# A change to a kernel

A Trainium2 kernel in raw Bass. Each change is traced through the code before it is run; then its result is given, and at the end why.

## The inputs

From the reference program:

~~~python
D_MODEL = 1024
BATCH = 1
SEQ = 256
DEPTH = 1
HEAD_DIM = 64
N_HEADS_FOX = 8
N_HEADS_MOBA = 8
FOX_WIDTH = N_HEADS_FOX * HEAD_DIM
MOBA_WIDTH = N_HEADS_MOBA * HEAD_DIM
MIX_WIDTH = FOX_WIDTH + MOBA_WIDTH
IN_WIDTH = 3 * FOX_WIDTH + 3 * MOBA_WIDTH + N_HEADS_FOX
Q_BLOCK = 128
MOBA_BLOCK = 256
MOBA_TOPK = 3
MOBA_Q_CHUNK = 64
NUM_BUCKETS = 32
MAX_DISTANCE = 128
N_EXPERTS = 32
TOP_K = 4
D_EXPERT = D_MODEL
SWIGLU_LIMIT = 7.0
SWIGLU_ALPHA = 1.702
EXPERT_ROW_BLOCK = 128
RMS_EPS = 1e-6
DEPTH_2 = 2
GRID_W = 64
A_HEADS = 8
A_KV_HEADS = 2
A_GROUPS = A_HEADS // A_KV_HEADS
ROPE_THETA = 10000.0
POOL_WINDOWS = (2, 4, 8, 16)
POOL_GROUP = 128
POOL_WIDTH = POOL_GROUP * len(POOL_WINDOWS)
C_HEADS = 8
NA_ROWS = 8
NA_COLS = 16
A_Q = A_HEADS * HEAD_DIM
A_KV = A_KV_HEADS * HEAD_DIM
C_W = C_HEADS * HEAD_DIM
N_BRANCH = 3
BRANCH_WIDTH = 512
IN_WIDTHS = (A_Q, A_KV, A_KV, POOL_WIDTH, C_W, C_W, C_W, N_BRANCH * D_MODEL)
D_IN = sum(IN_WIDTHS)
D_FF = 2816
CONV_W = 3
def setup_inputs(seed=0):
    out = dict(first_inputs(seed))
    for name, value in second_inputs(seed + 1).items():
        if name != "x":
            out[name + "_2"] = value
    return out
def setup_inputs(seed=0):
    import zlib
    import numpy as np
    out = dict(_drawn_inputs(seed))
    spreads = {}
    factors = {'g_post_ffn': 2.857,
     'b_gate_up': 8.0,
     'b_down': 8.0,
     'qk_norm_q_2': 5.612,
     'qk_norm_k_2': 5.384,
     'conv_b_2': 5.023}
    for name, (base, spread) in spreads.items():
        noise = np.random.default_rng([zlib.crc32(name.encode()), seed]).standard_normal(out[name].shape)
        drawn = base * np.exp(spread * noise) if base else spread * noise
        out[name] = jnp.asarray(drawn.astype(out[name].dtype))
    for name, factor in factors.items():
        out[name] = (out[name] * factor).astype(out[name].dtype)
    return out
~~~

## The kernel

This version passes the check below. Parts that the changes do not touch are left out, as marked.

~~~python
import math
import concourse.bass as bass
import numpy as np
from concourse import mybir
from contextlib import ExitStack
F32 = mybir.dt.float32
F32R = mybir.dt.float32r
I32 = mybir.dt.int32
U32 = mybir.dt.uint32
ALU = mybir.AluOpType
ACT = mybir.ActivationFunctionType
AX_X = mybir.AxisListType.X
P = 128
T = 256
TT = T // P
D = 1024
KC = D // P
UNIT = 2048
HEADS, DH = 8, 64
# ... lines 20 to 26 left out
RING = 6
RING_L = 3
HALVES = 2
MOE_UNITS = 12
STAGED = 6
AHEAD_UNTIL = 28
EXPERTS, TOPK = 32, 4
CAP = 64
# ... lines 35 to 40 left out
GRID_W, GRID_H = 64, T // 64
# ... lines 42 to 46 left out
FT = D_FF // P
# ... lines 48 to 51 left out
COLUMNS = 220
# ... lines 53 to 57 left out
def shape_tables():
    parts = {}
# ... lines 60 to 71 left out
    bands = []
# ... lines 73 to 90 left out
    parts["numbers"] = np.tile(np.arange(T), (P, 1))
    parts["fold"] = np.tile(np.eye(EXPERTS), (P // EXPERTS, 1))
# ... lines 93 to 117 left out
def halves_slots():
# ... lines 119 to 122 left out
    slots, owner, holds = {}, {}, {}
    for l in range(LAYERS):
        for u in SPLIT:
            slot = slot_of(l, u)
# ... lines 127 to 137 stand in the diff
        held_by[u] = of_slot[-1] if of_slot else None
        of_slot.append(u)
        turns[u] = len(of_slot)
    return order, slots, turns, held_by
# ... lines 142 to 144 left out
    def bank(self, name):
        if self.at % 8 == self.held:
            self.at += 1
        b = self.at % 8
        self.at += 1
        self.jobs[name] = [b, self.uses[b], 0]
        self.uses[b] += 1
    def tile(self, name):
        self.bank(name)
        self.tiles += 1
        self.jobs[name][2] = self.tiles
# ... lines 156 to 159 left out
    def attention(self, s, after_scores, after=None):
        for tt in range(TT):
# ... lines 162 to 168 left out
IN1 = [f"{n}{i}" for n in ("qa", "ka", "va", "qb", "kb", "vb") for i in range(2)]
# ... lines 170 to 185 left out
def plan_first():
    p = Plan()
    p.tile("cond")
    def ada_units(r, n):
        if f"ada{r}" not in p.jobs:
            p.bank(f"ada{r}")
        for k in range(n):
            p.unit(f"ada{r}")
# ... lines 194 to 211 stand in the diff
    project(IN1[2:6])
    p.attention("a", lambda: project(IN1[6:]))
    def two_modulations():
        ada_units(1, KC)
        ada_units(2, KC // 2)
        p.held = p.jobs["ada2"][0]
        ada_rows(1)
# ... lines 219 to 233 left out
def plan_layer():
# ... lines 235 to 239 left out
    def project_wide(names):
        for n in names:
            parts = [n + part for part in "ab"]
# ... lines 243 to 293 left out
        self.engine, self.semaphore, self.base, self.n = engine, semaphore, 0, 0
# ... lines 295 to 299 left out
        self.before, self.per_turn = (self.base + self.n if i is not None else 0), per_turn
# ... lines 301 to 304 left out
def build(nc, x_in, c_in, w_ada, b_ada, g_pre_mix, g_post_mix, w_in, b_forget, rel_bias, w_out, g_pre_ffn,
# ... lines 306 to 309 left out
    JF, JL = first.jobs, layer.jobs
    N_UNITS, N_TILES = layer.units, layer.tiles
    with ExitStack() as ctx:
        def sb(name, width, dt=F32, parts=P):
            return ctx.enter_context(nc.sbuf_tensor(name, [parts, width], dt))
        def sem(name):
            return ctx.enter_context(nc.semaphore(name))
# ... lines 317 to 323 left out
        with nc.sbuf_tensor("ring_low", [P, MOE_UNITS * UNIT], F32R) as ring_r:
            pass
        ring = sb("ring", MOE_UNITS * UNIT)
        with nc.sbuf_tensor("hT_hi", [P, KC * T], F32R) as hT_hi_t:
            pass
        hT_t = sb("hT", KC * T)
        hT = hT_t[:, :].rearrange("p (k t) -> p k t", k=KC)
# ... lines 331 to 336 stand in the diff
            pass
        with nc.sbuf_tensor("gated_lo_rest", [P, 12 * T], F32R) as gated_lo_rest_t:
            pass
        mixT_t = sb("mixT", 12 * T)
        mixT = mixT_t[:, :].rearrange("p (c t) -> p c t", c=12)
        with nc.sbuf_tensor("qkv_low", [P, 6 * 1024], F32R) as qkv_r:
            pass
        qkv = sb("qkv", 6 * 1024)
        with nc.sbuf_tensor("consts_low", [P, shape_table.shape[1]], F32R) as consts_r:
            pass
        consts = sb("consts", shape_table.shape[1])
        side = sb("side", 2048)
# ... lines 349 to 352 left out
        def const(name, parts=slice(0, P)):
            a, n = table_at[name]
            return consts[parts, a:a + n]
        def scratch(at, n):
            return ring[:, RING * UNIT + at:RING * UNIT + at + n]
        used = [0]
        def little(n):
            a = used[0]
            used[0] += n
            return small[:, a:a + n]
        def by_tile(a):
            return a.rearrange("p (t e) -> p t e", t=TT)
        ident, ones = const("ident"), const("ones")
        causal, bands = by_tile(const("causal")), const("bands").rearrange("p (s g t) -> p s g t", s=TT, g=4)
        eps, meansq, root, rstd, halves = little(1), little(TT), little(TT), little(TT), little(4)
        top, negtop, total, scale = (little(TT * HEADS) for _ in range(4))
# ... lines 369 to 374 left out
        modrows = [probs_t[:, 2048:2560], qkv[:, 0:512], qkv[:, 512:1024]]
        tables = scratch(4096, 4096).rearrange("p (t h k) -> p t h k", t=TT, h=HEADS)
        turned = scratch(8192, HEADS * (T + P)).rearrange("p (h q) -> p h q", h=HEADS)
        gpre_m, gpost_m, gpre_f, gpost_f = (scratch(1024 * i, 1024) for i in range(4))
        gate_m, gain_f, shift_f, gate_f = gpost_m, gpre_f, gpre_m, mixT_t[:, 2048:3072]
        hT1_hi, mix_lo = (gated_lo_rest_t[:, 0:KC * T].rearrange("p (k t) -> p k t", k=KC) for _ in range(2))
        bands_from, bands_n = table_at["bands"]
        hT1_lo = consts_r[:, bands_from:bands_from + bands_n].rearrange("p (k t) -> p k t", k=KC)
# ... lines 383 to 395 stand in the diff
        with nc.sbuf_tensor("pick_low", [P, KC * EXPERTS], F32R) as pick_r:
            pass
        wrt = sb("wrt", KC * EXPERTS)[:, :].rearrange("p (k e) -> p k e", k=KC)
        brt, logits = little(EXPERTS), by_tile(little(TT * EXPERTS))
        best, bestf, gate4 = (by_tile(little(TT * n)) for n in (8, 8, TOPK))
        gsum = little(TT)
        gates_te, chosen, place = (by_tile(little(TT * EXPERTS)) for _ in range(3))
        nblk, ends, starts = (little(1)[0:EXPERTS, :] for _ in range(3))
        blkpos = by_tile(little(TT * (BLOCKS + 1)))
# ... lines 405 to 443 left out
        slots = numbers[:, 0:CAP]
# ... lines 445 to 464 left out
        def gated_lo(c, n=None):
            part, at_ = (low_1, c) if c < FT - 12 else (low_2, c - (FT - 12))
# ... lines 467 to 478 left out
        columns, next_columns = sb("columns", COLUMNS), sb("next_columns", COLUMNS)
# ... lines 480 to 487 left out
        neighbours = nc.dram_tensor("neighbours", (LAYERS, P, TT, HEADS, T), F32, kind="Internal").ap()
        banks = [ctx.enter_context(nc.psum_tensor(f"bank{b}", [P, 512], F32)) for b in range(8)]
        consts_in, bada_in, gpre_in, small_in, x_in_sem = sem("consts_in"), sem("bada_in"), sem("gpre_in"), sem("small_in"), sem("x_in")
        columns_in, forget_in = sem("columns_in"), sem("forget_in")
# ... lines 492 to 498 stand in the diff
        bands_in, pick_ready = sem("bands_in"), sem("pick_ready")
        landed_l = [sem(f"landed_l{s}") for s in range(RING_L)]
        high_done, low_done, hT_high = (sem(n) for n in ("high_done", "low_done", "hT_high"))
        unit_done, tile_done = sem("unit_done"), sem("tile_done")
        unit_done_l, tile_done_l = sem("unit_done_l"), sem("tile_done_l")
        bank_free = [sem(f"bank_free{b}") for b in range(8)]
        bank_free_l = [sem(f"bank_free_l{b}") for b in range(8)]
        dve_own, act_own, pool_own = sem("dve_own"), sem("act_own"), sem("pool_own")
        negmax_ready, exp_done, prob_ready = (sem(n) for n in ("negmax_ready", "exp_done", "prob_ready"))
        squares, means, roots = sem("squares"), sem("means"), sem("roots")
        h_ready, fox_ready, scan_in, log_in = sem("h_ready"), sem("fox_ready"), sem("scan_in"), sem("log_in")
        table_out, rpb_out, table_in, x_mid = sem("table_out"), sem("rpb_out"), sem("table_in"), sem("x_mid")
        gates_in, gates_exp, route_ready = sem("gates_in"), sem("gates_exp"), sem("route_ready")
        bias_in = sem("bias_in")
        moe_used = [sem(f"moe_used{s}") for s in range(MOE_UNITS)]
        sel_ready, gathered, xrow_ready, xg_turned, xg_ready = (sem(n) for n in ("sel_ready", "gathered", "xrow_ready", "xg_turned", "xg_ready"))
        begins_ready, in_slot_ready, slots_filled, slots_ready, sums_clear = (
            sem(n) for n in ("begins_ready", "in_slot_ready", "slots_filled", "slots_ready", "sums_clear"))
        bias_high, bias_ready, y_high = sem("bias_high"), sem("bias_ready"), sem("y_high")
        clamped, sig_ready, act_ready, act_turned, actT_ready = (sem(n) for n in ("clamped", "sig_ready", "act_ready", "act_turned", "actT_ready"))
        y_ready, moe_done, tile_rows = sem("y_ready"), sem("moe_done"), sem("tile_rows")
        layer_in, params_in, gpost_in = sem("layer_in"), sem("params_in"), sem("gpost_in")
        bias_l_in, bias_masked = sem("bias_l_in"), sem("bias_masked")
        mixed_high, mixed_low, summed, low_copied, gated = (
            sem(n) for n in ("mixed_high", "mixed_low", "summed", "low_copied", "gated"))
        merged_sum, merged_high, hT_chunk = sem("merged_sum"), sem("merged_high"), sem("hT_chunk")
        qk_means, rope_ready, branch_ready, gated_ready = sem("qk_means"), sem("rope_ready"), sem("branch_ready"), sem("gated_ready")
        conv_in, conv_ready, gelu_ready = sem("conv_in"), sem("conv_ready"), sem("gelu_ready")
        out_done, cond_in, bdown_in, neighbours_out = (sem(n) for n in ("out_done", "cond_in", "bdown_in", "neighbours_out"))
# ... lines 528 to 543 left out
        def emptied(name):
            return bank_free[JF[name][0]], JF[name][1] + 1
        def emptied_l(name, l):
            b, use, _ = JL[name]
# ... lines 548 to 554 left out
        def unit_at(slot):
            return ring[:, slot * UNIT:(slot + 1) * UNIT]
# ... lines 557 to 559 left out
            return low_done, l * len(SPLIT) + (SPLIT.index(u) + 1)
        def split_halves(u, l):
            return halves_of[half_slot[l, u]]
        def first_landed(u):
# ... lines 564 to 574 stand in the diff
        def _(sp):
            w_in_v = w_in[0].rearrange("(k p) n -> p k n", p=P)
            w_out_v = w_out[0].rearrange("(k p) n -> p k n", p=P)
            sources = [w_ada[0, P * k:P * k + P, 0:UNIT] for k in range(KC)]
            sources += [w_in_v[:, :, 256 * u:256 * u + 256] for u in range(len(IN1))]
            sources += [w_ada[0, P * k:P * k + P, UNIT:2 * UNIT] for k in range(KC)]
            ada2 = [w_ada[0, P * k:P * k + P, 2 * UNIT:3 * UNIT] for k in range(KC)]
            out_sources = [w_out_v[:, 2 * u:2 * u + 2, :] for u in range(OUT_UNITS)]
            sources += ada2[:KC // 2] + out_sources[:2] + ada2[KC // 2:] + out_sources[2:]
            for u in first_order:
# ... lines 585 to 587 left out
                if first_held[u] is not None:
                    sp.wait_ge(unit_done, first_held[u] + 1)
                elif u == 26:
                    sp.wait_ge(unit_done, KC + len(IN1))
# ... lines 592 to 597 left out
                sp.dma_start(shape, source).then_inc(landed[first_slot[u]], 16)
# ... lines 599 to 602 left out
            def load_unit(e, u):
                if u < KC:
                    sp.dma_start(unit_at(u), hidden_rows(e)[:, u, :]).then_inc(landed_moe[u], 16)
                else:
                    wdn = w_down[0, bass.ds(e, 1)].rearrange("e (v p c) n -> (e p) v (c n)", p=P, c=2)
                    sp.dma_start(unit_at(u), wdn[:, u - KC, :]).then_inc(landed_moe[u], 16)
# ... lines 609 to 617 left out
                    load_staged(e, u)
            sp.wait_ge(*full("bturn7"))
            for u in (0, 1):
                load_staged(1, u)
# ... lines 622 to 637 stand in the diff
            for u in (6, 7):
                load_unit(0, u)
            sp.wait_ge(*full("logits4"))
            load_staged(1, 2)
            sp.wait_ge(*emptied("list"))
# ... lines 643 to 685 left out
        def _(pe):
            seen = Seen()
# ... lines 688 to 695 left out
            def take(name):
                b, use, _ = (JF if state["l"] is None else JL)[name]
                bank_emptied(b, use)
                return banks[b]
            def read(*names):
                jobs, last = JF if state["l"] is None else JL, {}
                for n in names:
                    b, use, _ = jobs[n]
                    last[b] = max(use + 1, last.get(b, 0))
                for b, times in last.items():
                    bank_emptied(b, times)
            def tile(last):
                last.then_inc(tile_done if state["l"] is None else tile_done_l, 1)
            def next_unit():
                u = state["unit"]
                state["unit"] += 1
                if state["l"] is None:
                    pe.wait_ge(*first_landed(u))
# ... lines 714 to 716 left out
            def used(last):
                last.then_inc(unit_done if state["l"] is None else unit_done_l, 1)
            def turn_tile(prefix, tt, shifted=()):
                if shifted:
                    read(*shifted)
                else:
                    pe.wait_ge(h_ready, seen(h_ready))
                for g in range(2):
                    b = take(f"{prefix}{2 * tt + g}")
                    for kk in range(4):
                        c = (4 * g + kk) * P
                        last = pe.transpose(b[:, kk * P:kk * P + P], htok[:, tt, c:c + P], ident)
                    tile(last)
            def next_halves(k):
                state["unit"] += 1
                return unit_halves(k, state["unit"] - 1)
            def unit_halves(k, u):
                if state["l"] is None:
                    pe.wait_ge(low_first, SPLIT_1.index(u) + 1)
                else:
                    pe.wait_ge(*low_half_done(u, state["l"]))
                return [a.rearrange("p (k n) -> p k n", k=k)
# ... lines 739 to 747 stand in the diff
                for i in range(2):
                    for k in range(KC):
                        last = split_product(b[:, i * T:i * T + T], [a[:, k, i * P:i * P + P] for a in w_halves],
                                             [a[:, k, :] for a in hT_halves()], k == 0, k == KC - 1)
                used(last)
            def split_project(name):
                b, w_halves = take(name), next_halves(KC)
# ... lines 755 to 757 left out
            def split_project_tile(b, w_halves, tt, groups=()):
                for k in range(KC):
                    if groups and k % 4 < 3:
                        pe.wait_ge(hT_chunk, seen(hT_chunk))
# ... lines 762 to 766 left out
            def wide_project_T(name):
                w_high, w_low = next_halves(KC)
                for i, part in enumerate("ab"):
                    b = take(name + part)
                    rows = slice(i * P, i * P + P)
                    for k in range(KC):
                        pe.matmul(b[:, :].rearrange("p (h t) -> p h t", h=2), w_high[:, k, rows], hT_both[:, :, k, :],
                                  start=(k == 0), stop=False, skip_group_check=True)
                        last = pe.matmul(b[:, T:2 * T], w_low[:, k, rows], hT_hi[:, k, :], start=False, stop=(k == KC - 1),
                                         skip_group_check=True)
# ... lines 777 to 789 left out
            def split_rows_by_tile(bs, rows, units, await_rows, chunks):
                w_halves = {}
# ... lines 792 to 806 left out
            def split_rows_product(name, rows, chunks, await_rows, by_tile=0):
                bs = [take(f"{name}{j}") for j in range(4)]
                for u in range(chunks // 2):
# ... lines 810 to 813 left out
                    w_halves = next_halves(2)
# ... lines 815 to 839 left out
            def values(s, value):
                for tt in range(TT):
                    pe.wait_ge(prob_ready, seen(prob_ready))
# ... lines 843 to 854 left out
                for p in range(PAIRS):
# ... lines 856 to 858 left out
                    for c in range(TT):
                        for h in pair:
                            o = DH * (h % 2)
                            if causal_only:
                                last = pe.matmul(b[o:o + DH, c * P:T], value(h, c), turned[:, h, c * T:c * T + T - c * P],
                                                 start=(c == 0), stop=(c == TT - 1), skip_group_check=True)
                            else:
                                last = pe.matmul(b[o:o + DH, 0:T], value(h, c), turned_l[:, h, c, :], start=(c == 0),
                                                 stop=(c == TT - 1))
# ... lines 868 to 874 stand in the diff
                    take(f"ada{r}")
                    for j in range(4):
                        pe.matmul(b[32 * j:32 * j + 32, :], pick12[:, 4 * r + j, :], bada, start=True, stop=False)
                for k in ks:
                    weights = first_unit(next_unit())
                    for j in range(4):
                        last = pe.matmul(b[32 * j:32 * j + 32, :], condrep[:, k, :],
                                         weights[:, 512 * j:512 * j + 512], start=False, stop=(k == KC - 1))
                    used(last)
            def ada_rows(r):
                read(f"ada{r}")
# ... lines 886 to 914 stand in the diff
                    last = pe.matmul(b[o:o + DH, 0:T], wfdup[:, k, :], hT[:, k, :], start=(k == 0), stop=(k == KC - 1))
            tile(last)
            project_set(IN1[2:6])
            read(*IN1[0:6])
# ... lines 919 to 1092 left out
            for l in range(LAYERS):
# ... lines 1094 to 1136 left out
                for u in range(6):
                    bs, w_halves = [take(f"branch{u}{i}") for i in range(2)], next_halves(4)
# ... lines 1139 to 1166 left out
        def _(dve):
            own, seen = Chain(dve, dve_own), Seen()
            state = dict(l=None)
            def await_full(name):
                dve.wait_ge(*(full(name) if state["l"] is None else full_l(name, state["l"])))
            def await_own(name):
                dve.wait_ge(*(emptied(name) if state["l"] is None else emptied_l(name, state["l"])))
            def leave(last, name):
                job, free = (JF, bank_free) if state["l"] is None else (JL, bank_free_l)
                last.then_inc(free[job[name][0]], 1)
            def bank(name):
                return banks[(JF if state["l"] is None else JL)[name][0]]
# ... lines 1179 to 1191 left out
            def normalise(between=lambda: None):
                for tt in range(TT):
# ... lines 1194 to 1197 left out
                    dve.tensor_tensor(probs[:, tt, :, 0:n], probs[:, tt, :, 0:n],
                                      scale[:, r].unsqueeze(2).broadcast_to([P, HEADS, n]), ALU.mult).then_inc(prob_ready, 1)
                    if tt == 0:
                        between()
            def row_scale():
                dve.wait_ge(roots, seen(roots))
                own(dve.reciprocal(rstd, root))
# ... lines 1205 to 1207 left out
            def weighted(tt, sources, gate, done):
                for half in range(2):
                    columns_ = slice(512 * half, 512 * half + 512)
                    dve.wait_ge(squares, seen(squares))
                    if half == 1:
                        dve.tensor_tensor(meansq[:, tt:tt + 1], halves[:, 2 * tt:2 * tt + 1],
                                          halves[:, 2 * tt + 1:2 * tt + 2], ALU.add).then_inc(means, 1)
                    done(dve.tensor_tensor(htok[:, tt, columns_], sources[half], gate[:, columns_], ALU.mult), half)
            def tile_rstd(tt):
                dve.wait_ge(roots, seen(roots))
                own(dve.reciprocal(rstd[:, tt:tt + 1], root[:, tt:tt + 1]))
            def layer_rows(prefix, tt, gate):
                if tt == 0:
                    dve.wait_ge(tile_rows, seen(tile_rows))
                else:
                    await_full(f"{prefix}3")
                names = [f"{prefix}{2 * tt + half}" for half in range(2)]
                weighted(tt, [bank(n)[:, :] for n in names], gate, lambda last, half: leave(last, names[half]))
            def layer_scaled(prefix, tt, signal):
                tile_rstd(tt)
                await_own(f"{prefix}{2 * tt + 1}")
                scaled(tt).then_inc(signal, 1)
            dve.memset(eps, EPS)
            dve.memset(zeros, 0.0)
            dve.memset(wfdup, 0.0)
# ... lines 1233 to 1240 stand in the diff
                ada_rows(r, 0, takes)
            def ada_rows(r, first_row, takes):
                for j, what in enumerate(takes, first_row):
                    n, half = f"mod{4 * r + j}", slice(512 * (j % 2), 512 * (j % 2) + 512)
                    await_full(n)
                    leave(what(bank(n)[:, :], half), n)
            def shift(to):
                return lambda row, half: dve.tensor_copy(to[:, half], row)
            def gain(to, g):
                return lambda row, half: dve.scalar_tensor_tensor(out=to[:, half], in0=row, scalar=1.0,
# ... lines 1251 to 1300 stand in the diff
                last = dve.tensor_copy(wfdup[:, :, group], wf)
            last.then_inc(forget_in, 1)
            first_low(2, 3)
            await_full("forget")
            leave(dve.tensor_scalar(fz, bank("forget")[0:FOX_ROWS, 0:T], bforget[0:FOX_ROWS, :], None, ALU.add),
                  "forget")
            await_own("forget")
            dve.scalar_tensor_tensor(out=fa, in0=fz, scalar=-1.0, in1=fz, op0=ALU.mult, op1=ALU.max)\
# ... lines 1309 to 1527 left out
            for l in range(LAYERS):
# ... lines 1529 to 1624 left out
                for u in range(BRANCH_UNITS):
                    for i in range(2):
                        n, c = f"branch{u}{i}", 4 * (u % 2) + 2 * i
                        await_full(n)
                        part = gates[u // 2][:, c:c + 2, :]
# ... lines 1630 to 1669 left out
        def _(act):
            own, seen = Chain(act, act_own), Seen()
            state = dict(l=None)
            def await_full(name):
                act.wait_ge(*(full(name) if state["l"] is None else full_l(name, state["l"])))
            def bank(name):
                return banks[(JF if state["l"] is None else JL)[name][0]]
            def leave(last, name):
                job, free = (JF, bank_free) if state["l"] is None else (JL, bank_free_l)
                last.then_inc(free[job[name][0]], 1)
# ... lines 1680 to 1700 left out
            def take_root():
                act.activation(root, meansq, ACT.Sqrt, bias=eps).then_inc(roots, 1)
# ... lines 1703 to 1708 left out
            def tile_root(tt):
                act.activation(root[:, tt:tt + 1], meansq[:, tt:tt + 1], ACT.Sqrt, bias=eps).then_inc(roots, 1)
            def squares_of(tt, sources):
                to = htok[:, tt, :] if state["l"] is None else squared[tt][0]
# ... lines 1713 to 1715 left out
            def layer_squares(prefix, tt):
                if tt == 0:
                    act.wait_ge(tile_rows, seen(tile_rows))
                else:
                    await_full(f"{prefix}3")
                squares_of(tt, [bank(f"{prefix}{2 * tt + half}")[:, :] for half in range(2)])
            def post_root(tt):
                act.wait_ge(means, seen(means))
                tile_root(tt)
            def pre_root(tt, signal):
                act.wait_ge(signal, seen(signal))
                to = qkv[:, 2048 + 1024 * tt:3072 + 1024 * tt] if state["l"] is None else squared[tt][1]
# ... lines 1728 to 1737 stand in the diff
            act.wait_ge(cleared, 1)
            square_x()
            def first_high(*numbers):
                for n in numbers:
                    u = SPLIT_1[n]
                    if HALVES <= n < len(IN1):
                        act.wait_ge(unit_done, SPLIT_1[n - HALVES] + 1)
# ... lines 1745 to 1755 stand in the diff
                    to = views[n[:-1]]
                    if n[0] == "v":
                        copy(n, to[:, :, 256 * i:256 * i + 256])
                    else:
                        copy(n, to[:, 2 * i:2 * i + 2, :], scale=QK_SCALE if n[0] == "q" else 1.0)
            for i in range(2):
                first_high(i + HALVES)
                projections([IN1[i]], proj1)
# ... lines 1764 to 1766 left out
            act.activation(fe, fe, ACT.Ln, bias=ones[0:FOX_ROWS, 0:1]).then_inc(scan_in, 1)
# ... lines 1768 to 1777 left out
            def turn_and_out_high(s, between=()):
# ... lines 1779 to 1781 left out
                for p in range(PAIRS):
                    await_full(f"{s}out{p}")
# ... lines 1784 to 1826 left out
            def rows_high(i):
                act.wait_ge(down_done, i + 1)
                for half in range(2):
                    here = slice(CAP * half, CAP * half + CAP)
                    last = act.activation(y_halves[here, half, :], banks[6][here, :], ACT.Copy,
                                          scale=slot_gate[here, bass.ds(i, 1)])
# ... lines 1833 to 1844 left out
            def turn_high(prefix, tt, column, groups=(0, 1)):
                tokens = slice(P * tt, P * tt + P)
                for g in groups:
                    n = f"{prefix}{2 * tt + g}"
                    await_full(n)
                    for kk in range(4):
                        k = 4 * g + kk
                        last = act.activation(hT_hi[:, k, tokens], bank(n)[:, kk * P:kk * P + P], ACT.Copy,
                                              scale=column[:, k:k + 1])
# ... lines 1854 to 1862 left out
            for l in range(LAYERS):
# ... lines 1864 to 1927 left out
                for i in range(12):
# ... lines 1929 to 1933 left out
                    parts = [gates[f // KC][:, f % KC, :] for f in (2 * i, 2 * i + 1)]
# ... lines 1935 to 1974 left out
                for c in range(UPAIRS):
                    if c >= 2:
                        act.wait_ge(conv_ready, l * (UPAIRS - 1) + (c - 1))
                    for half, name in enumerate(("val", "gate")):
                        n = f"{name}{c}"
                        j = 2 * c + half
                        if j < 3:
                            await_full(n)
                        else:
                            copy_low(n, lambda m: conv[j % 4][:, m, :])
                            take_high(l, FIRST_UP + j + 3)
                            act.wait_ge(summed, seen(summed))
                        for m in range(2):
                            f = FT * half + 2 * c + m
                            last = act.activation(conv[j % 4][:, m, :], up_part(bank, j, m), ACT.Identity, scale=tap(l, 44, f),
                                                  bias=c_bias[:, f:f + 1])
# ... lines 1991 to 2000 left out
        def _(pool):
# ... lines 2002 to 2004 left out
            for layer_ in range(LAYERS):
# ... lines 2006 to 2008 left out
                         ((0, 44), 1, conv_rows[88:132, :]), ((44, 88), 1, along(conv_b, layer_)),
                         ((88, 92), 1, along(pool_scale, layer_))]
                assert len(loads) == COLUMNS_IN
# ... lines 2012 to 2018 stand in the diff
            loads = [(consts[:, masks], shape_table[:, masks]), (consts[:, rest], shape_table[:, rest]),
                     (wf, w_f), (rel33[0:BUCKETS, :], rel_bias),
                     *[(bforget[group, :], b_forget[0].rearrange("(h a) -> h a", a=1)) for group in fox_groups]]
# ... lines 2022 to 2030 stand in the diff
            pool.wait_ge(table_out, 16)
            pool.dma_start(distances.rearrange("q h d -> q (h d)"),
                           distance_rows.rearrange("h d -> (h d)").partition_broadcast(P)).then_inc(table_out, 16)
# ... lines 2034 to 2043 left out
            for to, source in loads:
                pool.dma_start(to, source).then_inc(vectors_in, 16)
# ... lines 2046 to 2050 left out
            for layer_ in range(LAYERS):
                for r in range(GRID_H):
                    for rk in range(GRID_H):
                        start = layer_ * GRID_W * pitch + (rk - r + NA_ROWS - 1) * RPB_ROW + NA_COLS - 1
                        source = bass.AP(rpb_copies.tensor, start, [[pitch - 1, GRID_W], [RPB_HEAD, HEADS], [1, GRID_W]])
                        to = neighbours[layer_, GRID_W * (r % 2):GRID_W * (r % 2) + GRID_W, r // 2, :,
                                        GRID_W * rk:GRID_W * rk + GRID_W]
                        pool.dma_start(to, source).then_inc(neighbours_out, 16)
            pool.wait_ge(h_ready, 3)
# ... lines 2060 to 2063 left out
            pool.tensor_tensor(bias_halves[1], brows, bias_halves[0].bitcast(F32), ALU.subtract).then_inc(bias_ready, 1)
            def pick_rows(rows):
                pool.tensor_copy(pick_r[:, 0:4 * CAP].rearrange("p (r s) -> p r s", r=4),
                                 ident[:, rows].unsqueeze(2).broadcast_to([P, 4, CAP])).then_inc(pick_ready, 1)
# ... lines 2068 to 2088 left out
            for l in range(LAYERS):
# ... lines 2090 to 2111 left out
                for c in range(UPAIRS):
                    pool.wait_ge(gelu_ready, l * UPAIRS + (c + 1))
                    value, gate = conv[2 * (c % 2)], conv[2 * (c % 2) + 1]
                    high = gated_hi[:, 2 * c:2 * c + 2, :]
# ... lines 2116 to 2137 left out
~~~

## The check

Each version is built for the chip and then run in the instruction-level simulator with its race detector on. The run must end, and the outputs must be finite and agree with the reference within bounds. A version can fail by a data race, a semaphore race, a deadlock, NaN or inf, wrong values, a read of memory that it has not written, or a refusal by the build. The simulator fills memory that was never written with NaN and refuses most reads of bytes that still belong to an earlier tile. The race detector takes semaphore waits and drains, with what follows from them, as order. Queue order serves between TensorE's matmuls and transposes, except in the row-tile case below; on another engine it does not order a compute instruction's write after an earlier compute instruction's read, whatever the distance. It also counts as data races, when nothing orders them, two engines on one PSUM bank and 32-partition quadrant, reads included; two matmuls from different row tiles of one tiling mode into one bank and quadrant; and two Pool instructions in which different Q7 cores both read or both write the same 16 partitions, the cores being counted from each operand's start partition. A wait on an engine's compute instruction covers its earlier compute instructions. Most reads of SBUF or PSUM bytes last written under another tensor's name are refused, padding included.

## Change 1, to the kernel above

~~~diff
--- before.py
+++ after.py
@@ -127,11 +127,13 @@
             owner[l, u], slots[l, u], holds[slot] = holds.get(slot), slot, (l, u)
     return slots, owner
 def first_slots():
-    at_bands, at_qkv, at_side, at_htok = range(RING, RING + 4)
+    at_bands, at_qkv, at_side, at_htok, at_tables, at_tables_2, at_probs, at_values = range(RING, RING + 8)
     order = [*range(FIRST_OUT_1 + 2), *OUT_1[2:], *range(FIRST_OUT_1 + 2, LAST_OUT_1)]
-    slots = {u: u % RING for u in range(26)}
-    slots.update({26: at_bands, 27: at_qkv, 28: at_side, 29: at_htok, 30: 2, 31: 3, 32: 4, 33: 5, 38: 0, 39: 1,
-                  34: 2, 35: 3, 36: at_bands, 37: at_side})
+    slots = {u: u for u in range(RING)}
+    slots.update({6: at_tables, 7: at_tables_2, 8: at_probs, 9: at_values})
+    slots.update({u: (u - 10) % RING for u in range(10, 26)})
+    slots.update({26: at_bands, 27: at_qkv, 28: at_side, 29: at_htok, 30: 4, 31: 5, 32: 0, 33: 1, 38: 2, 39: 3,
+                  34: 4, 35: 5, 36: at_bands, 37: at_side})
     turns, held_by, holds = {}, {}, {}
     for u in order:
         of_slot = holds.setdefault(slots[u], [])
@@ -194,18 +196,17 @@
     def ada_rows(r):
         for j in row_order(r):
             p.tile(f"mod{4 * r + j}")
-    def ada(r):
-        ada_units(r, KC)
-        ada_rows(r)
     def project(names):
         for n in names:
             p.bank(n)
             p.unit(n)
-    ada(0)
+    ada_units(0, KC - 2)
     for l in range(LAYERS):
         p.tile(f"columns{l}")
     for j in range(4):
         p.tile(f"h{j}")
+    ada_units(0, 2)
+    p.tile("modcols")
     project(IN1[:2])
     p.tile("table")
     p.tile("forget")
@@ -331,6 +332,8 @@
         x = sb("x", TT * D)[:, :].rearrange("p (t d) -> p t d", t=TT)
         htok_t = sb("htok", TT * D)
         htok = htok_t[:, :].rearrange("p (t d) -> p t d", t=TT)
+        with nc.sbuf_tensor("probs_low", [P, TT * HEADS * T], F32R) as probs_r:
+            pass
         probs_t = sb("probs", TT * HEADS * T)
         probs = probs_t[:, :].rearrange("p (t h k) -> p t h k", t=TT, h=HEADS)
         with nc.sbuf_tensor("out_halves", [P, 1024 + T], F32R) as out_r:
@@ -383,13 +386,14 @@
         mix_hi = hT_hi_t[:, :].rearrange("p (k t) -> p k t", k=KC)
         fox_rhs = side[0:FOX_ROWS, :].rearrange("p (h k) -> p h k", h=HEADS)
         bada, trow = mixT_t[64:76, 2560:3072], mixT_t[96:96 + HEADS, 2048:2560]
-        crow = mixT_t[96:96 + KC, 2560:2560 + P]
+        crow, gprow = (mixT_t[96:96 + KC, 2560 + P * i:2560 + P * i + P] for i in range(2))
         pick12 = const("picks", slice(64, 76))[:, 0:12 * 32].rearrange("p (c m) -> p c m", c=12)
         buckets = const("picks", slice(0, BUCKETS + 1))
         condrep = little(KC * 32).rearrange("p (k m) -> p k m", k=KC)
         wf = little(KC * HEADS).rearrange("p (k n) -> p k n", k=KC)
         wfdup = probs_t[:, 3584:3584 + KC * DH].rearrange("p (k n) -> p k n", k=KC)
         bforget, rel33 = little(1), little(HEADS)
+        gpre_cols, shift_cols, gain_cols = (little(KC) for _ in range(3))
         fcum = little(T)[0:FOX_ROWS, :]
         fz, fa, fe, fm = (probs_t[0:FOX_ROWS, 2560 + T * i:2560 + T * i + T] for i in range(4))
         fox_groups = [slice(a, a + HEADS) for a in range(0, FOX_ROWS, 32)]
@@ -492,7 +496,8 @@
         fox_in, vectors_in = sem("fox_in"), sem("vectors_in")
         cleared, cond_rows = sem("cleared"), sem("cond_rows")
         high_first, low_first, out_high, hT_whole = (sem(n) for n in ("high_first", "low_first", "out_high", "hT_whole"))
-        landed = [sem(f"landed{s}") for s in range(RING + 4)]
+        h1_chunk = sem("h1_chunk")
+        landed = [sem(f"landed{s}") for s in range(RING + 8)]
         first_order, first_slot, first_turn, first_held = first_slots()
         landed_moe = [sem(f"landed_moe{s}") for s in range(MOE_UNITS)]
         landed_staged = [sem(f"landed_staged{s}") for s in range(STAGED)]
@@ -564,11 +569,19 @@
             return landed[first_slot[u]], 16 * first_turn[u]
         def first_unit(u):
             s = first_slot[u]
-            return unit_at(s) if s < RING else (const("bands"), qkv[:, 0:UNIT], side[:, :], htok_t[:, :])[s - RING]
+            if s < RING:
+                return unit_at(s)
+            return (const("bands"), qkv[:, 0:UNIT], side[:, :], htok_t[:, :], unit_at(8), unit_at(9), probs_t[:, 0:UNIT],
+                    qkv[:, 4096:4096 + UNIT])[s - RING]
         def first_halves(u):
             n = SPLIT_1.index(u)
             high = MOE_UNITS - HALVES + n % HALVES if n < len(IN1) else MOE_UNITS - OUT_UNITS + n - len(IN1)
-            return [ring_r[:, slot * UNIT:(slot + 1) * UNIT] for slot in (high, first_slot[u])]
+            s = first_slot[u]
+            if s < RING:
+                low = ring_r[:, s * UNIT:(s + 1) * UNIT]
+            else:
+                low = {RING + 6: probs_r[:, 0:UNIT], RING + 7: qkv_r[:, 4096:4096 + UNIT]}[s]
+            return [ring_r[:, high * UNIT:(high + 1) * UNIT], low]
         def rows_unit(slot):
             return unit_at(slot).rearrange("p (k n) -> p k n", k=2)
         @block.sync
@@ -622,16 +635,16 @@
             sp.wait_ge(*full("bout3"))
             load_staged(1, 4)
             sp.wait_ge(unit_done, 33 + 1)
-            for u in (4, 5):
+            for u in (0, 1):
                 load_unit(0, u)
             sp.wait_ge(unit_done, 35 + 1)
-            for u in (2, 3):
+            for u in (4, 5):
                 load_unit(0, u)
             sp.wait_ge(unit_done, 37 + 1)
             for u in (3, 5):
                 load_staged(1, u)
             sp.wait_ge(unit_done, first.units)
-            for u in (0, 1, 8, 9, 10, 11):
+            for u in (2, 3, 8, 9, 10, 11):
                 load_unit(0, u)
             sp.wait_ge(h_ready, 3)
             sp.wait_ge(*emptied("mod11"))
@@ -739,9 +752,10 @@
                         for a in (first_halves(u) if state["l"] is None else split_halves(u, state["l"]))]
             def hT_halves():
                 return (hT1_hi, hT1_lo) if state["l"] is None else (hT_hi, hT_lo)
-            def split_product(out, a, b, start, stop):
+            def split_product(out, a, b, start, stop, interleaved=False):
                 for i, (a_half, b_half) in enumerate(((0, 0), (1, 0), (0, 1))):
-                    last = pe.matmul(out, a[a_half], b[b_half], start=start and i == 0, stop=stop and i == 2)
+                    last = pe.matmul(out, a[a_half], b[b_half], start=start and i == 0, stop=stop and i == 2,
+                                     skip_group_check=interleaved)
                 return last
             def split_project_T(name):
                 b, w_halves = take(name), next_halves(KC)
@@ -868,7 +882,10 @@
                     tile(last)
             pe.wait_ge(consts_in, 16)
             pe.wait_ge(cond_rows, 1)
-            tile(pe.transpose(take("cond")[:, 0:KC], crow, const("ident", slice(96, 96 + KC))[:, 96:96 + KC]))
+            b, ident8 = take("cond"), const("ident", slice(96, 96 + KC))[:, 96:96 + KC]
+            pe.transpose(b[:, 0:KC], crow, ident8)
+            pe.wait_ge(gpre_in, 16)
+            tile(pe.transpose(b[:, KC:2 * KC], gprow, ident8))
             def ada_units(r, ks):
                 b = banks[JF[f"ada{r}"][0]]
                 if ks[0] == 0:
@@ -886,29 +903,48 @@
                 for j in row_order(r):
                     tile(pe.matmul(take(f"mod{4 * r + j}")[:, :], ones[32 * j:32 * j + 1, :],
                                    modrows[r][32 * j:32 * j + 1, :], start=True, stop=True))
-            def ada(r):
-                ada_units(r, range(KC))
-                ada_rows(r)
             read("cond")
             pe.wait_ge(bada_in, 16)
-            ada(0)
+            ada_units(0, range(KC - 2))
             pe.wait_ge(columns_in, 16 * LAYERS * COLUMNS_IN)
             for l in range(LAYERS):
                 b = take(f"columns{l}")
                 pe.transpose(b[:, 0:P], params[:, l, 0, :], ident)
                 tile(pe.transpose(b[:, P:COLUMNS], params[0:COLUMNS - P, l, 1, :], ident[0:COLUMNS - P, 0:COLUMNS - P]))
-            turn_tile("h", 0)
-            turn_tile("h", 1, ("mod0", "mod1"))
-            read(*[f"h{j}" for j in range(4)])
+            pe.wait_ge(h_ready, seen(h_ready))
+            for g in range(4):
+                b = take(f"h{g}")
+                for kk in range(2):
+                    for tt in range(TT):
+                        c = (2 * g + kk) * P
+                        last = pe.transpose(b[:, kk * T + tt * P:kk * T + tt * P + P], htok[:, tt, c:c + P], ident)
+                tile(last)
+            ada_units(0, range(KC - 2, KC))
+            read("ada0")
+            b = take("modcols")
+            for c in range(4):
+                last = pe.matmul(b[:, 4 * c:4 * c + 4], modrows[0][:, P * c:P * c + P], ident[:, 0:P:32], start=True, stop=True)
+            tile(last)
+            def first_project_T(name):
+                b, w_halves = take(name), next_halves(KC)
+                for k in range(KC):
+                    if k % 2 == 0:
+                        pe.wait_ge(h1_chunk, k // 2 + 1)
+                    else:
+                        read(f"h{k // 2}")
+                    for i in range(2):
+                        last = split_product(b[:, i * T:i * T + T], [a[:, k, i * P:i * P + P] for a in w_halves],
+                                             [a[:, k, :] for a in hT_halves()], k == 0 and i == 0, k == KC - 1, True)
+                used(last)
             def project_set(names):
                 for n in names:
                     (split_project if n[0] == "v" else split_project_T)(n)
-            project_set(IN1[0:2])
+            first_project_T(IN1[0])
+            project_set(IN1[1:2])
             pe.wait_ge(small_in, SMALL_IN)
             pe.wait_ge(cleared, 1)
             tile(pe.matmul(take("table")[0:HEADS, :], rel33[0:BUCKETS + 1, :], buckets, start=True, stop=True))
             pe.wait_ge(forget_in, 1)
-            pe.wait_ge(hT_whole, 1)
             b = take("forget")
             for k in range(KC):
                 for o in (0, DH):
@@ -1233,8 +1269,11 @@
             dve.memset(bforget, 0.0)
             dve.memset(rel33[BUCKETS:BUCKETS + 1, :], 1.0).then_inc(cleared, 1)
             await_full("cond")
+            dve.tensor_copy(gpre_cols, bank("cond")[:, KC:2 * KC])
             leave(dve.tensor_copy(condrep, bank("cond")[:, 0:KC].unsqueeze(2).broadcast_to([P, KC, 32])), "cond")
-            dve.wait_ge(gpre_in, 16)
+            for l, to in enumerate((columns, next_columns)):
+                await_full(f"columns{l}")
+                leave(dve.tensor_copy(to[:, :], bank(f"columns{l}")[:, 0:COLUMNS]), f"columns{l}")
             def ada(r, takes):
                 await_full(f"ada{r}")
                 leave(dve.tensor_copy(modrows[r], bank(f"ada{r}")[:, :]), f"ada{r}")
@@ -1251,50 +1290,40 @@
                                                                   in1=g[:, half], op0=ALU.add, op1=ALU.mult)
             def gate(to, g):
                 return lambda row, half: dve.tensor_tensor(to[:, half], row, g[:, half], ALU.mult)
-            row_scale()
-            for tt in range(TT):
-                last = dve.scalar_tensor_tensor(out=htok[:, tt, :], in0=x[:, tt, :], scalar=rstd[:, tt:tt + 1], in1=gpre_m,
-                                                op0=ALU.mult, op1=ALU.mult)
-            own(last)
-            await_full("ada0")
-            leave(dve.tensor_copy(modrows[0], bank("ada0")[:, :]), "ada0")
-            for tt in range(TT):
-                parts = [htok[:, tt, 512 * half:512 * half + 512] for half in range(2)]
-                for half, part in enumerate(parts):
-                    await_full(f"mod{2 + half}")
-                    last = dve.scalar_tensor_tensor(out=part, in0=bank(f"mod{2 + half}")[:, :], scalar=1.0, in1=part,
-                                                    op0=ALU.add, op1=ALU.mult)
-                    if tt == 1:
-                        leave(last, f"mod{2 + half}")
-                if tt == 0:
-                    own(last)
-                else:
-                    await_own("mod3")
-                for half, part in enumerate(parts):
-                    await_full(f"mod{half}")
-                    last = dve.tensor_tensor(part, part, bank(f"mod{half}")[:, :], ALU.add)
-                    if tt == 1:
-                        leave(last, f"mod{half}")
-                if tt == 0:
-                    last.then_inc(h_ready, 1)
             def first_low(*numbers):
                 for n in numbers:
                     dve.wait_ge(high_first, n + 1)
                     u = SPLIT_1[n]
                     high, low = first_halves(u)
                     dve.tensor_tensor(low, first_unit(u), high.bitcast(F32), ALU.subtract).then_inc(low_first, 1)
-            for j in range(4):
-                if j == 2:
-                    first_low(0)
+            row_scale()
+            for tt in range(TT):
+                last = dve.tensor_scalar(htok[:, tt, :], x[:, tt, :], rstd[:, tt:tt + 1], None, ALU.mult)
+            last.then_inc(h_ready, 1)
+            await_full("ada0")
+            leave(dve.tensor_copy(modrows[0], bank("ada0")[:, :]), "ada0")
+            first_low(0)
+            await_full("modcols")
+            by_row = bank("modcols")[:, 0:16].rearrange("p (c j) -> p j c", c=4)
+            dve.tensor_copy(shift_cols.rearrange("p (j c) -> p j c", j=2), by_row[:, 0:2, :])
+            leave(dve.scalar_tensor_tensor(out=gain_cols.rearrange("p (j c) -> p j c", j=2), in0=by_row[:, 2:4, :], scalar=1.0,
+                                           in1=gpre_cols.rearrange("p (j c) -> p j c", j=2), op0=ALU.add, op1=ALU.mult),
+                  "modcols")
+            await_own("modcols")
+            def whole(k):
+                await_full(f"h{k // 2}")
+                dve.tensor_scalar(hT[:, k, :], bank(f"h{k // 2}")[:, k % 2 * T:k % 2 * T + T], gain_cols[:, k:k + 1],
+                                  shift_cols[:, k:k + 1], ALU.mult, ALU.add).then_inc(hT_whole, 1)
+            for k in range(KC):
+                if k % 4 < 2:
+                    whole(k + 2)
                 dve.wait_ge(hT_high, seen(hT_high))
-                part = (slice(0, P), slice(4 * (j % 2), 4 * (j % 2) + 4), slice(P * (j // 2), P * (j // 2) + P))
-                last = dve.tensor_tensor(hT1_lo[part], bank(f"h{j}")[:, :].rearrange("p (k t) -> p k t", k=4),
-                                         hT1_hi[part].bitcast(F32), ALU.subtract)
-                leave(last, f"h{j}")
+                last = dve.tensor_tensor(hT1_lo[:, k, :], hT[:, k, :], hT1_hi[:, k, :].bitcast(F32), ALU.subtract)
+                if k % 2 == 0:
+                    last.then_inc(h1_chunk, 1)
+                else:
+                    leave(last, f"h{k // 2}")
             first_low(1)
-            for l, to in enumerate((columns, next_columns)):
-                await_full(f"columns{l}")
-                leave(dve.tensor_copy(to[:, :], bank(f"columns{l}")[:, 0:COLUMNS]), f"columns{l}")
             dve.wait_ge(small_in, SMALL_IN)
             dve.wait_ge(cleared, 1)
             for group in fox_groups[:2]:
@@ -1728,10 +1757,10 @@
                 own(act.activation(to, x[:, tt, :], ACT.Square, scale=D ** -0.5, accum_out=meansq[:, tt:tt + 1]))
                 tile_root(tt)
             act.dma_start(crow, c_in[0].rearrange("(k p) -> k p", p=P)).then_inc(cond_in, 16)
+            act.dma_start(gprow, g_pre_mix[0].rearrange("(k p) -> k p", p=P)).then_inc(gpre_in, 16)
             act.dma_start(bada, b_ada[0].rearrange("(r n) -> r n", n=512)).then_inc(bada_in, 16)
             early = sum(table_at[n][1] for n in ("ident", "ones", "picks"))
             act.dma_start(consts[:, 0:early], shape_table[:, 0:early]).then_inc(consts_in, 16)
-            act.dma_start(gpre_m, g_pre_mix[0].partition_broadcast(P)).then_inc(gpre_in, 16)
             act.wait_ge(cond_in, 16)
             act.activation(crow, crow, ACT.Silu).then_inc(cond_rows, 1)
             act.wait_ge(x_in_sem, 16)
@@ -1745,11 +1774,19 @@
                     act.wait_ge(*first_landed(u))
                     act.activation(first_halves(u)[0], first_unit(u), ACT.Copy).then_inc(high_first, 1)
             first_high(0)
-            for j in range(4):
-                await_full(f"h{j}")
-                act.activation(hT1_hi[:, 4 * (j % 2):4 * (j % 2) + 4, P * (j // 2):P * (j // 2) + P],
-                               bank(f"h{j}")[:, :].rearrange("p (k t) -> p k t", k=4), ACT.Copy).then_inc(hT_high, 1)
             first_high(1)
+            act.wait_ge(*emptied("modcols"))
+            for k in range(KC):
+                if k % 4 < 2:
+                    await_full(f"h{k // 2}")
+                    raw = bank(f"h{k // 2}")[:, k % 2 * T:k % 2 * T + T]
+                    for to in (hT, hT1_hi):
+                        last = act.activation(to[:, k, :], raw, ACT.Identity, scale=gain_cols[:, k:k + 1],
+                                              bias=shift_cols[:, k:k + 1])
+                else:
+                    act.wait_ge(hT_whole, seen(hT_whole))
+                    last = act.activation(hT1_hi[:, k, :], hT[:, k, :], ACT.Copy)
+                last.then_inc(hT_high, 1)
             def projections(names, views):
                 for n in names:
                     i = int(n[-1])
@@ -2012,7 +2049,7 @@
                 for rows, i, source in loads:
                     pool.dma_start(params[slice(*rows), layer_, i, :], source).then_inc(columns_in, 16)
             pool.wait_ge(cleared, 1)
-            pool.wait_ge(unit_done, KC - 2)
+            pool.wait_ge(*first_landed(KC + 1))
             early = sum(table_at[n][1] for n in ("ident", "ones", "picks"))
             w_f = w_in[0].rearrange("(k p) n -> p k n", p=P)[:, :, 6 * MIX:6 * MIX + HEADS]
             masks, rest = slice(early, bands_from), slice(bands_from + bands_n, shape_table.shape[1])
@@ -2022,9 +2059,6 @@
             assert 16 * len(loads) == SMALL_IN
             for to, source in loads:
                 pool.dma_start(to, source).then_inc(small_in, 16)
-            for j in range(4):
-                pool.wait_ge(*emptied(f"h{j}"))
-            pool.tensor_tensor(hT, hT1_hi.bitcast(F32), hT1_lo.bitcast(F32), ALU.add).then_inc(hT_whole, 1)
             pool.dma_start(side[0:FOX_ROWS, :], fox_table).then_inc(fox_in, 16)
             pool.wait_ge(*emptied("table"))
             pool.dma_start(distance_rows, trow).then_inc(table_out, 16)
~~~

### Trace

1. Inventory, in diff order.
- `first_slots`: units 6–9 go to new slots 10–13; units 10–25 use `(u - 10) % RING`; units 30–35, 38 and 39 are renumbered.
- Plan: `ada0` is split 6 + 2 around columns and h; `modcols` replaces mod0–3.
- SBUF: alias `probs_low`, row block `gprow`, and three `little(KC)`.
- Semaphores: `h1_chunk` and four more `landed`.
- `first_unit` and `first_halves` learn the new slots; SP's MoE prefetch is renumbered.
- PE: a second transpose in `cond`, h by chunk pairs, `modcols`, `first_project_T`, and the `hT_whole` wait removed.
- DVE: scale only in token layout; gain and shift applied to transposed banks.
- ACT: gprow DMA, and half of the hT chunks.
- Pool: a different wait, and its hT add and four waits removed.

2. Do the slot numbers index the right bytes? RING is 6, so bands, qkv, side, htok, tables, tables_2, probs, values are 6 to 13. In `first_unit`, s-RING of 4, 5, 6, 7 gives `unit_at(8)`, `unit_at(9)`, `probs_t[:, 0:UNIT]`, `qkv[:, 4096:4096 + UNIT]`. In `first_halves`, `RING + 6` and `RING + 7` name the same bytes through `probs_r` and `qkv_r`. `probs_low` and `probs` are both 2·8·256 = 4096 columns, allocated at the same point, so they coincide.

3. Do the ring turns agree with the MoE loads? Slot 0 holds 0, 10, 16, 22, 32; slot 1 ends 23, 33; slot 2 ends 24, 38; slot 3 ends 25, 39; slots 4 and 5 hold 20, 30, 34 and 21, 31, 35. SP loads MoE units 0, 1 after `unit_done` 34 (frees 32, 33), 4, 5 after 36 (frees 34, 35), and 2, 3 after all units (frees 38, 39). Each reload waits for its last holder.

4. Are units 6–9 loaded over live bytes? `tables` is scratch 4096–8191, ring units 8 and 9; the high halves of units 8 and 9 use ring slots 10 and 11. The printed path to tables goes through `emptied("table")`, and PE's table matmul follows ada units 6 and 7. Unit 8 covers probs columns 0–2047; `modrows[0]` is 2048–2559, fz to fm 2560–3583, wfdup from 3584. Unit 9 covers qkv 4096–6143, while `pre_root` writes 2048–4095. No overlap appears.

5. Does the in-place low write meet a wrong-name read? `first_low(0)` waits `high_first` 1, so ACT has read unit 8 already; it then writes `probs_r`, and PE reads `probs_r` after `low_first` 1. Attention refills probs later, following PE's projections. The homes of `params` and of the individual q, k, v views are in left-out lines.

6. PSUM plan: cond 0, ada0 1, columns 2 and 3, h0–h3 4–7, modcols 0 again, qa0 1, qa1 2, table 3, forget 4 (the initial `held` is not printed). PE's order matches: cond, ada 0–5, columns, four h tiles, ada 6–7, modcols, projections. Tile counts run cond 1, columns 2–3, h 4–7, modcols 8. `take("modcols")` needs cond left, which DVE does at condrep. qa1 needs columns0, which DVE now copies early.

7. Is there a cycle? DVE waits for columns, which need six ada units and Pool's column DMAs, neither of which needs later DVE work. DVE then raises `h_ready`; PE transposes and finishes ada0; DVE copies modrows and leaves ada0; `read("ada0")` lets modcols run. `first_low(0)` stands between, and needs only ACT's `first_high(0)`, which needs unit 8 landed. Units 6–9 have no earlier holder. It closes.

8. Is modcols the right arithmetic? lhsT is 128 columns of modrows, rhs `ident[:, 0:P:32]`: out[m, j] = modrows[32j, 128c+m]. Column 4c+j is read by `"p (c j) -> p j c"`. Rows 0, 1 are shift and 2, 3 scale, as the removed code used mod0/1 and mod2/3. Column k = 4j+c covers features 128k to 128k+127, matching gprow's transpose. Gain is (1+scale)·g, then hT = gain·(x·rstd)ᵀ + shift: the old formula. All 128 rows of modrows are written by four 32-partition quadrants, so no NaN meets the zeros.

9. Same-engine DVE reads: gpre_cols is written before condrep's `leave`. PE's `read("cond")` precedes columns, and DVE waits for columns, so the write is ordered before its read. `await_own("modcols")` covers both gain_cols and shift_cols; ACT waits the same count. Each vector instruction has one PSUM tensor input.

10. The chunk loop. At k=0 DVE runs whole(2) from h1 while ACT reads h0; at k=1, whole(3). ACT raises `hT_high` 1, 2, then waits `hT_whole` 1, 2 for chunks 2, 3. At k=4, 5 DVE reads h3 and ACT h2; chunks 6, 7 then wait `hT_whole` 3, 4. DVE's kth low waits `hT_high` k+1. Banks never coincide, and neither side waits for something behind itself. DVE rereading its own hT[2] goes through ACT's wait and `hT_high` 3.

11. Is each h bank freed too early? `leave` for h0 is on k=1, after `hT_high` 2, hence after both ACT reads; h2 after `hT_high` 6. h1 and h3 were read only by DVE's own `whole`, which ACT's wait covers.

12. `first_project_T`: even k waits `h1_chunk` 1 to 4, odd k waits h0 to h3 emptied. `start` is true only for k=0, i=0, first product. The PSUM page of the Trainium skill says this clears the whole bank's bits in the quadrants written, so the i=1 half's first matmul overwrites and later ones add. A second start would have lost the first half; none is issued. Units are counted once by `used`.

13. Does forget still see all of hT without the `hT_whole` wait? PE has waited for h3 emptied, raised by k=7's low after `hT_high` 8. Every ACT write precedes that, and so does every DVE `whole`. Yes.

14. Pool's removed waits: the `side` DMA is now ordered only after unit 9 landed (and `cleared`). Earlier users of side are not printed; printed ones, units 28 and 37 and fox_rhs, come later. Were params kept there, PE's column transposes would race, but nothing printed says so. The new `first_landed(9)` count is 16 on a slot used once. Small loads write wf, rel33 and bforget after `cleared`.

15. Legality: gprow (partitions 96–103, columns 2688–2815) misses crow, trow and bada; both cond transposes use row tile 96 with the matching identity block. `small` grows 24 columns; its width is left out. Left-out mentions of mod0–3 or of `hT_high` cannot be judged.

16. Weighing: no fault follows from the printed lines. The riskiest new access is PE's forget read of hT, closed by `leave(last, f"h{k // 2}")` at k=7 behind `dve.wait_ge(hT_high, seen(hT_high))`. Residual doubt lies in the unseen homes of params and the width of small. The forecast is a pass.

Verdict before the run: it passes the check (chance of passing: 76 in 100).

### Result

The version passed the check. It also gave the right result on a Trainium2 chip.

## Why change 1 passed

A near version failed with a data race:

~~~text
PsumBankConflict: PSUM bank conflict (core 0): DVE READ(bank4) and the earlier Activation READ(bank4) both use PSUM bank 4, partitions 0-31, and nothing orders them: the earlier instruction is Activation instruction #10 and engine DVE is only synchronized with Activation instructions through #8.
Prior Instruction I-9621 : ACT Activation wait:S[tile_done]>=4 out=[dt.float32r@gated_lo_rest_set:[[3072, 128], [1, 256]]] in=[dt.float32@bank4_set:[[512, 128], [1, 256]], dt.float32@small_set+676:[[2040, 128], [1, 1]], dt.float32@small_set+684:[[2040, 128], [1, 1]], 0] func=ActivationFunctionType.Identity  update:S[hT_high]++1
[cut]
~~~

From that version to this one (the hunks that bear on the fault; 6 others are left out):

~~~diff
--- before.py
+++ after.py
@@ -1305,19 +1311,11 @@
                   "modcols")
             await_own("modcols")
-            def first_low(*numbers):
-                for n in numbers:
-                    dve.wait_ge(high_first, n + 1)
-                    u = SPLIT_1[n]
-                    high, low = first_halves(u)
-                    dve.tensor_tensor(low, first_unit(u), high.bitcast(F32), ALU.subtract).then_inc(low_first, 1)
             def whole(k):
                 await_full(f"h{k // 2}")
                 dve.tensor_scalar(hT[:, k, :], bank(f"h{k // 2}")[:, k % 2 * T:k % 2 * T + T], gain_cols[:, k:k + 1],
                                   shift_cols[:, k:k + 1], ALU.mult, ALU.add).then_inc(hT_whole, 1)
-            whole(0)
             for k in range(KC):
-                if k + 1 < KC:
-                    whole(k + 1)
-                dve.wait_ge(hT_whole, k + 1)
+                if k % 4 < 2:
+                    whole(k + 2)
                 dve.wait_ge(hT_high, seen(hT_high))
                 last = dve.tensor_tensor(hT1_lo[:, k, :], hT[:, k, :], hT1_hi[:, k, :].bitcast(F32), ALU.subtract)
@@ -1779,10 +1775,17 @@
                     act.activation(first_halves(u)[0], first_unit(u), ACT.Copy).then_inc(high_first, 1)
             first_high(0)
+            first_high(1)
             act.wait_ge(*emptied("modcols"))
             for k in range(KC):
-                await_full(f"h{k // 2}")
-                act.activation(hT1_hi[:, k, :], bank(f"h{k // 2}")[:, k % 2 * T:k % 2 * T + T], ACT.Identity,
-                               scale=gain_cols[:, k:k + 1], bias=shift_cols[:, k:k + 1]).then_inc(hT_high, 1)
-            first_high(1)
+                if k % 4 < 2:
+                    await_full(f"h{k // 2}")
+                    raw = bank(f"h{k // 2}")[:, k % 2 * T:k % 2 * T + T]
+                    for to in (hT, hT1_hi):
+                        last = act.activation(to[:, k, :], raw, ACT.Identity, scale=gain_cols[:, k:k + 1],
+                                              bias=shift_cols[:, k:k + 1])
+                else:
+                    act.wait_ge(hT_whole, seen(hT_whole))
+                    last = act.activation(hT1_hi[:, k, :], hT[:, k, :], ACT.Copy)
+                last.then_inc(hT_high, 1)
             def projections(names, views):
                 for n in names:
~~~

The likeliest place to break was the transposed h banks, which ACT and DVE both evacuate. The PSUM skill page states the rule, and the message confirms it: two engines on one bank and quadrant collide, reads included, unless a wait orders them.

The passing code splits the banks. Under `if k % 4 < 2:` ACT reads only h0 and h2. `whole(k + 2)` gives DVE only h1 and h3, and the other chunks' ACT copies read `hT[:, k, :]` from SBUF after `act.wait_ge(hT_whole, seen(hT_whole))`. Plan order puts h0 to h3 in banks 4 to 7, so no bank has two readers.

In the near version, DVE ran `whole(0)` and `whole(k + 1)` over every bank, while ACT read every bank for `hT1_hi`. I-9621 is ACT's first chunk: `tile_done` 4 is h0 and the bank is 4. DVE was synchronized only through ACT #8, not #10, so a DVE read of bank 4 ran unordered. By the printed lines it is `whole(0)` or `whole(1)`, the only DVE reads of h0; the message does not name which. DVE's `hT_high` wait came only after those reads.

The skill page measured ACT-read against DVE-read collisions on trn2 as error 1004 with wrong data. The near version on a chip: not run.

The trace in hindsight. The forecast was right. Step 10 decided it: with DVE on h1 and h3 and ACT on h0 and h2, "Banks never coincide". The near message also shows h0 in bank 4, as step 6 counted. Step 16 ranked the forget read of hT as riskiest, whereas the near run broke at the shared h-bank reads.

One false list: step 3's "slots 4 and 5 hold 20, 30, 34 and 21, 31, 35" omits 4, 14 and 5, 15; its reload conclusion stands. Step 12 overstates one point: a second `start` at k=0, i=1 would have lost only the first half's chunk-0 sum, since the chunks after it would still add up. The other counts hold. Steps 5, 14 and 15 left open the unseen homes of params and the views, and the width of `small`; the pass settles these for the build and simulator, and the right chip result agrees.

To carry over. When an evacuation is split between ACT and DVE, list for each PSUM bank every reader on either engine and the wait between them, because two unordered reads of one bank and quadrant already conflict.
